# A change to a kernel

A Trainium2 kernel in raw Bass. Each change is traced through the code before it is run; then its result is given, and at the end why.

## The inputs

From the reference program:

~~~python
D_MODEL = 2048
BATCH = 1
SEQ = 512
DEPTH = 1
DEC_BATCH = 8
DEC_SEQ = 1
PAST_LEN = 4096
PAGE_SIZE = 128
GROUP_WIDTH = D_MODEL // 4
SSD_WIDTH = GROUP_WIDTH
SSD_HEAD_DIM = 64
SSD_HEADS = SSD_WIDTH // SSD_HEAD_DIM
SSD_GROUPS = 2
SSD_STATE = 64
SSD_CONV = 4
SSD_CHUNK = 128
XBC_WIDTH = SSD_WIDTH + 2 * SSD_GROUPS * SSD_STATE
S5_WIDTH = GROUP_WIDTH
S5_CH = 16
S5_GROUPS = S5_WIDTH // S5_CH
S5_STATE = 64
SC_WIDTH = GROUP_WIDTH
SC_CONV = 3
POOL_WIDTH = GROUP_WIDTH
POOL_WINDOWS = (2, 4, 8, 16)
POOL_GROUP = POOL_WIDTH // len(POOL_WINDOWS)
POOL_HIST = max(POOL_WINDOWS) - 1
N_MEM = 256
XA_HEADS = 4
XA_HEAD_DIM = D_MODEL // XA_HEADS
D_FF = 4 * D_MODEL
EPS = 1e-6
IN_SPLIT_SIZES = (SSD_WIDTH, XBC_WIDTH, SSD_HEADS, S5_WIDTH, SC_WIDTH, SC_WIDTH, SC_WIDTH, POOL_WIDTH)
IN_WIDTH = sum(IN_SPLIT_SIZES)
kernel_name = 'hymba_ssd_s5_conv_pool_step'
~~~

The reference program's inputs, by name, type and shape:

~~~text
x_prompt: float32 [1, 512, 2048]
x_sample: float32 [8, 1, 2048]
mem_prompt: float32 [1, 256, 2048]
state_ssd_conv: float32 [1, 8, 3, 768]
state_ssd: float32 [1, 8, 8, 64, 64]
state_s5_re: float32 [1, 8, 32, 64]
state_s5_im: float32 [1, 8, 32, 64]
state_sconv: float32 [1, 8, 2, 512]
state_pool: float32 [1, 8, 15, 512]
cache_mem_k: float32 [1, 8, 256, 4, 512]
cache_mem_v: float32 [1, 8, 256, 4, 512]
norm_mix_g: float32 [1, 2048]
w_in: float32 [1, 2048, 3848]
ssd_conv_w: float32 [1, 4, 768]
ssd_conv_b: float32 [1, 768]
ssd_dt_bias: float32 [1, 8]
ssd_a_log: float32 [1, 8]
ssd_d: float32 [1, 8]
s5_lam_re: float32 [1, 32, 64]
s5_lam_im: float32 [1, 32, 64]
s5_log_dt: float32 [1, 32]
s5_b_re: float32 [1, 32, 64, 16]
s5_b_im: float32 [1, 32, 64, 16]
s5_c_re: float32 [1, 32, 16, 64]
s5_c_im: float32 [1, 32, 16, 64]
s5_d: float32 [1, 512]
s5_w_glu: float32 [1, 512, 512]
s5_b_glu: float32 [1, 512]
sc_conv_w: float32 [1, 3, 512]
pool_w: float32 [1, 4, 128, 128]
pool_scale: float32 [1, 512]
mix_out_g: float32 [1, 2048]
w_out: float32 [1, 2048, 2048]
norm_xa_g: float32 [1, 2048]
norm_mem_g: float32 [1, 2048]
w_q: float32 [1, 2048, 2048]
w_k: float32 [1, 2048, 2048]
w_v: float32 [1, 2048, 2048]
w_o: float32 [1, 2048, 2048]
norm_mlp_g: float32 [1, 2048]
w_up: float32 [1, 2048, 8192]
w_down: float32 [1, 8192, 2048]
final_norm_g: float32 [2048]
~~~

## The kernel

This version passes the check below. Parts that the changes do not touch are left out, as marked.

~~~python
from contextlib import ExitStack
import numpy as np
import concourse.bass as bass
from concourse import mybir
from concourse.alu_op_type import AluOpType as ALU
F32 = mybir.dt.float32
F32R = mybir.dt.float32r
ACT = mybir.ActivationFunctionType
AX = mybir.AxisListType
P = 128
D = 2048
KT = D // P
SEQ = 512
# ... lines 14 to 19 stand in the diff
DFF = 4 * D
EPS = 1e-6
NH = 8
HD = 64
CH = 128
NC = SEQ // CH
NST = 16
# ... lines 27 to 43 left out
NCH = SEQ // LC
# ... lines 45 to 49 left out
FIRST = (0, 2, 1, 3)
# ... lines 51 to 75 left out
    def __call__(self, ins, sem=None):
        sem = sem or self.own
        ins.then_inc(sem, 1)
        self.n[sem] = self.n.get(sem, 0) + 1
        at = self.n[sem]
# ... lines 81 to 91 left out
def build(nc, io, consts_ap, outs):
# ... lines 93 to 95 left out
    xscr = nc.dram_tensor("xscr", [P, KT, TOK], F32, kind="Internal").ap()
# ... lines 97 to 102 left out
    R_H = base
    R_A = R_H + KT * TOK * 4
    R_B = R_A + 2 * KT * TOK * 4
    R_W = R_B + 2 * KT * TOK * 4
    R_S = R_W + 10 * 4096
    here = {"at": R_S}
    def at(name, shape, off, dt=F32):
        return nc.alloc_sbuf_tensor_at(name, shape, dt, offset=off)
    def small(name, shape, dt=F32):
        n = 4
        for s in shape[1:]:
            n *= s
        t = at(name, shape, here["at"], dt)
        here["at"] += (n + 31) // 32 * 32
        assert here["at"] <= 229344, here["at"]
        return t
    ctx = ExitStack()
    with ctx:
        def sem(name):
            return ctx.enter_context(nc.semaphore(name))
        h = at("h", [P, KT, TOK], R_H)
        xT = at("xT", [P, KT, TOK], R_H)
        y = at("y", [P, KT, TOK], R_H)
        LO = KT * TOK * 4
        xh = at("xh", [P, KT, TOK], R_A, F32R)
        xl = at("xl", [P, KT, TOK], R_A + LO, F32R)
# ... lines 129 to 139 left out
        raw = at("raw", [P, 2, 1024], R_W)
        whi = at("whi", [P, 4, 1024], R_W + 8192, F32R)
        wlo = at("wlo", [P, 4, 1024], R_W + 8192 + 16384, F32R)
        xnat = at("xnat", [P, 5, D], R_B)
        mnat = at("mnat", [P, 2, D], R_B + 32768)
        msq = at("msq", [P, D], R_B + 24576)
# ... lines 146 to 151 stand in the diff
        plnat = at("plnat", [NS * PH, GW], R_H + 16640 + 5120)
        memh = at("memh", [P, KT, NMEM], R_B, F32R)
        meml = at("meml", [P, KT, NMEM], R_B + 16384, F32R)
        dte = at("dte", [NH, 3, TOK], R_H + 16640)
# ... lines 156 to 175 left out
        turn = at("turn", [P, 2, NST, NCH], R_H + 23808)
# ... lines 177 to 224 left out
        idn = small("idn", [P, P])
        ones = small("ones", [P, P])
        causal = small("causal", [P, P])
        mks = small("mks", [P, 112])
        gains = small("gains", [P, 6, KT])
# ... lines 230 to 233 left out
        dtb = small("dtb", [NH, 4])
        rB = small("rB", [P, TOK])
        po = at("po", [P, XAD], here["at"])
        ssq = small("ssq", [P, TOK])
# ... lines 238 to 247 stand in the diff
        plS = small("plS", [P, 4, NS])
        h0 = small("h0", [P, 2, NST, NS])
        sde = small("sde", [NH, 8])
        scn = small("scn", [P, 4, 10])
        cvt = small("cvt", [P, 6, 11])
        plt = small("plt", [P, 4, 23])
        s5o = small("s5o", [P, 2, NS + 1, NST])
        rmem = small("rmem", [P, 8])
# ... lines 256 to 261 stand in the diff
        prs = small("prs", [NS, NMEM])
        selq = small("selq", [48, NS], F32R)
        ssc = small("ssc", [P, 2, NS])
        rT = small("rT", [P, 8])
# ... lines 266 to 269 left out
        aux = ctx.enter_context(nc.psum_tensor("aux", [P, 4, 512], F32))
        s = Signals()
        s.cst_in = sem("cst_in")
        s.gain_in = sem("gain_in")
# ... lines 274 to 284 left out
        s.xs_st = sem("xs_st")
        s.raw0 = sem("raw0")
        s.raw1 = sem("raw1")
        s.w_hi = sem("w_hi")
        s.w_lo = sem("w_lo")
        s.pe_unit = sem("pe_unit")
        s.tile_free = sem("tile_free")
        s.x_tr = sem("x_tr")
        s.x_ev = sem("x_ev")
        s.split_hi = sem("split_hi")
        s.split_lo = sem("split_lo")
        s.sq_done = sem("sq_done")
        s.ss_done = sem("ss_done")
# ... lines 298 to 305 stand in the diff
        s.st_ev = sem("st_ev")
# ... lines 307 to 313 stand in the diff
        s.s5_ask = sem("s5_ask")
        s.s5_mm = sem("s5_mm")
# ... lines 316 to 345 left out
        s.cst2_in = sem("cst2_in")
# ... lines 347 to 426 left out
        s.pool_own = sem("pool_own")
        raw_rdy = (s.raw0, s.raw1)
        x_in = (s.x_in0, s.x_in1, s.x_in2, s.x_in3)
# ... lines 430 to 436 left out
        def halves(t):
            return t.rearrange("p (a b) -> p a b", a=2)
# ... lines 439 to 463 left out
        ctx.enter_context(nc.allow_non_contiguous_dma(reason="small parameters and states"))
        block = ctx.enter_context(nc.Block())
# ... lines 466 to 479 stand in the diff
                                            C_U5 + P * (slot // 2):C_U5 + P * (slot // 2) + P]).then_inc(raw_rdy[pos % 2], 16)
            def load(T, slot, src, shape):
                sp.wait_ge(s.w_hi, 4 * T + (slot - 1))
                sp.wait_ge(s.w_lo, 4 * T + (slot - 1))
                dst = raw[:, slot % 2, :].rearrange("p (k n) -> p k n", n=shape)
                sp.dma_start(dst, src).then_inc(raw_rdy[slot % 2], 16)
# ... lines 486 to 490 left out
            def dma(out, in_, sm):
                sp.dma_start(out, in_).then_inc(sm, 16)
# ... lines 493 to 502 stand in the diff
            dma(dwt[:], kp(io["w_in"])[:, :, C_DT:C_DT + NH], s.cst2_in)
            dma(dtb[:, 0:1], io["ssd_dt_bias"].rearrange("(h a) -> h a", a=1), s.cst2_in)
            dma(dtb[:, 1:2], io["ssd_a_log"].rearrange("(h a) -> h a", a=1), s.cst2_in)
# ... lines 506 to 509 left out
            sp.wait_ge(s.s5_y, 4)
            for i in range(2):
                sp.dma_start(mnat[:, i, :], io["mem"][P * i:P * i + P, :]).then_inc(s.mem_in, 16)
# ... lines 513 to 521 left out
            def load_piece(hd, i):
                n = 16 * hd + i
                kv, b = i // NS, i % NS
                if n >= 4:
                    j = n - 4
                    if (j % 16) < NS:
                        sp.wait_ge(s.ss_ev, NS * (j // 16) + j % 16 + 1)
                    else:
                        sp.wait_ge(s.spv, 2 * (j // 16) + (j % 16 - NS) // 4 + 1)
                else:
                    sp.wait_ge(s.split_lo, 32 + 16)
                src = io["cache_k" if kv == 0 else "cache_v"][b].rearrange("(m p) n -> p m n", p=P)
                sp.dma_start(piece[:, n % 4, :, :], src[:, :, XAD * hd:XAD * hd + XAD]).then_inc(pc_in[n % 4], 16)
# ... lines 535 to 573 left out
            for c in range(4):
                sp.wait_ge(s.f_nat, taken(5 * c + 5, True))
                sp.wait_ge(s.f_dve, taken(5 * c + 5, False))
# ... lines 577 to 579 left out
            sp.wait_ge(s.out_st, 16 * N_OUT)
        @block.gpsimd
        def _(pool):
            step = Steps(pool, s.pool_own)
            def lo_unit(T, slot):
                pool.wait_ge(s.w_hi, 4 * T + slot + 1)
                pool.tensor_tensor(wlo[:, slot, :], raw[:, slot % 2, :], whi[:, slot, :].bitcast(F32),
                                   ALU.subtract).then_inc(s.w_lo, 1)
            def lo_first(pos):
                pool.wait_ge(s.w_hi, pos + 1)
                pool.tensor_tensor(wlo[:, FIRST[pos], :], raw[:, pos % 2, :], whi[:, FIRST[pos], :].bitcast(F32),
                                   ALU.subtract).then_inc(s.w_lo, 1)
# ... lines 592 to 605 stand in the diff
                    pool.wait_ge(s.s5_dv, 1)
                else:
# ... lines 608 to 623 left out
            for k in range(12):
                pool.wait_ge(s.oh_hi, k + 1)
                pool.tensor_tensor(ol[:, k, :], q[:, k, :], oh[:, k, :].bitcast(F32), ALU.subtract).then_inc(s.oh_lo, 1)
# ... lines 627 to 629 left out
        def _(act):
            step = Steps(act, s.act_own)
            def hi_units(first, last, T0=T_KV):
                for g in range(first, last):
# ... lines 634 to 636 left out
                    act.activation(whi[:, slot, :], raw[:, slot % 2, :], ACT.Copy).then_inc(s.w_hi, 1)
            def hi_first(pos):
                act.wait_ge(raw_rdy[pos % 2], 16 * (pos // 2 + 1))
                act.activation(whi[:, FIRST[pos], :], raw[:, pos % 2, :], ACT.Copy).then_inc(s.w_hi, 1)
            def hi_turn(T):
                hi_slots(T, range(4))
            def hi_slots(T, slots):
                for slot in slots:
                    act.wait_ge(raw_rdy[slot % 2], 32 * T + 16 * (slot // 2 + 1))
                    act.wait_ge(s.pe_unit, 4 * T + (slot - 3))
                    act.activation(whi[:, slot, :], raw[:, slot % 2, :], ACT.Copy).then_inc(s.w_hi, 1)
# ... lines 648 to 657 stand in the diff
                rows(20 + 16 * i, 16, io[g].rearrange("(i h) n -> i (h n)", h=2))
            rows(52, 24, io["ssd_conv_w"].rearrange("j (k p) -> (j k) p", p=P))
            rows(76, 6, io["ssd_conv_b"].rearrange("(k p) -> k p", p=P))
# ... lines 661 to 672 stand in the diff
                act.wait_ge(s.row_tr, 2)
                t = lin[:, 2, 0:106]
                for out, src in ((s5p[:, 5, :], t[:, 0:16]), (c4[:, 0, :], t[:, 16:20]),
                                 (s5p[:, 3:5, :].rearrange("p a b -> p (a b)"), t[:, 20:52]),
                                 (cvw[:].rearrange("p k j -> p j k"), t[:, 52:76].rearrange("p (j k) -> p j k", j=4)),
                                 (cvb[:], t[:, 76:82]),
# ... lines 679 to 701 stand in the diff
            def turned(t):
                return t.rearrange("p (j k) -> p k j", j=LC)
            def lanes(t):
                return t.rearrange("(g c) n -> c g n", c=16)
            def turn_u(f):
# ... lines 707 to 709 left out
                step(act.activation(turned(up[:, f % 2, 0:SEQ]), chunked(u5[:, f, 0:SEQ]), ACT.Copy))
                step(act.activation(up[:, f % 2, SEQ:TOK], u5[:, f, SEQ:TOK], ACT.Copy))
# ... lines 712 to 727 stand in the diff
            dma(scnat[:], io["state_sconv"], s.st_in)
            dma(plnat[:], io["state_pool"], s.st_in)
            act.wait_ge(s.s5_ask, 1)
            act.activation(s5p[:, 5, :], s5p[:, 5, :], ACT.Exp).then_inc(s.s5_act, 1)
            act.wait_ge(s.s5_ask, 2)
# ... lines 733 to 748 stand in the diff
            def s5_weights(f):
                act.wait_ge(s.s5_mm, mm_n(f, 1))
                for c in range(2):
                    act.activation(etw[:, c, :, :].rearrange("p a b -> p (a b)"), aux[:, c, :], ACT.Copy).then_inc(s.s5_ac, 1)
                act.wait_ge(s.s5_mm, mm_n(f, 2))
                act.wait_ge(s.fp_st, 16 * (f + 1))
                act.activation(fw[:], aux[:, 2, 0:P], ACT.Copy).then_inc(s.s5_ac, 1)
# ... lines 756 to 761 left out
            def s5_rows_out(f):
                if f >= 1:
                    act.wait_ge(s.ys_st, 144 * f)
                for i in range(2):
                    act.wait_ge(s.s5_mm, mm_n(f, 4 + i))
                    act.activation(yc[:, i:8:2, :], aux[:, 2 + i, 0:4 * NY].rearrange("p (a b) -> p a b", a=4),
                                   ACT.Copy).then_inc(s.s5_ac, 1)
# ... lines 769 to 782 left out
            def mem_rows(g):
                for k in range(4 * g, 4 * g + 4):
                    act.wait_ge(s.mem_tr, k + 1)
                    act.activation(memh[:, k, :], aux[:, k % 4, 0:NMEM], ACT.Copy,
                                   scale=gains[:, 3, k:k + 1]).then_inc(s.mem_hi, 1)
            def store_tile(t):
                act.wait_ge(s.tile_free, t + 1)
# ... lines 790 to 805 stand in the diff
                    if n == 51:
# ... lines 807 to 809 left out
                        act.activation(rmem[:, 2:4], rmem[:, 2:4], ACT.Sqrt).then_inc(s.mem_r, 1)
# ... lines 811 to 859 left out
            act.activation(cvt[:], xb[:, :, SEQ:SEQ + 11], ACT.Copy).then_inc(s.tails, 1)
# ... lines 861 to 910 left out
            def pool_tail(i):
                act.activation(plt[:, i, :], pu[:, i % 2, SEQ:PH + TOK], ACT.Copy).then_inc(s.tails, 1)
# ... lines 913 to 929 left out
            def norm_squares(j, ready, count):
                act.wait_ge(ready, count)
                for i in range(4):
                    act.wait_ge(s.ss_done, KT + 4 * j + max(i - 1, 0))
                    act.activation((sqt, hsq)[i % 2][:], y[:, 4 * NORM_ORDER[j] + i, :], ACT.Square).then_inc(s.sq_done, 1)
# ... lines 935 to 978 left out
            def mix_hi(k):
                act.activation(mixh[:, k, :], y[:, k, :], ACT.Copy).then_inc(s.split_hi, 1)
# ... lines 981 to 996 left out
            act.wait_ge(s.split_lo, KT + 8)
            dma(h[:, 8:16, :], xscr[:, 8:16, :], s.h_in)
            act.wait_ge(s.split_lo, KT + 12)
# ... lines 1000 to 1002 left out
            act.wait_ge(s.split_lo, 2 * KT)
# ... lines 1004 to 1016 left out
            def residual_pair(m, n, t, mo, g):
                for i in range(2):
                    act.wait_ge(s.tile_free, t + (i + 1))
                    act.wait_ge(s.ss_done, n + i)
                    src = flat(h)[:, bass.ds(TOK * (m + i), TOK)]
                    act.activation(flat(mo)[:, bass.ds(TOK * (m + i), TOK)], src, ACT.Copy,
                                   scale=gains[:, g, bass.ds(m + i, 1)]).then_inc(s.split_hi, 1)
                    act.activation(sqt[:], src, ACT.Square).then_inc(s.sq_done, 1)
# ... lines 1025 to 1036 left out
            def o_hi(first, last):
                for k in range(first, last):
                    act.activation(oh[:, k, :], q[:, k, :], ACT.Copy).then_inc(s.oh_hi, 1)
            for hd in range(XAH):
# ... lines 1041 to 1045 left out
                for tt in range(4):
# ... lines 1047 to 1050 left out
                    act.activation(pr[:], aux[:, 2, 0:NMEM], ACT.Exp, scale=SCALE,
                                   bias=smx[:, 1:2], accum_out=smx[:, 2:3]).then_inc(s.p_exp, 1)
# ... lines 1053 to 1063 left out
                act.activation(prs[:], aux[0:NS, 2, 0:NMEM], ACT.Exp, scale=SCALE, bias=smx[0:NS, 5:6],
                               accum_out=smx[0:NS, 6:7]).then_inc(s.sp_exp, 1)
# ... lines 1066 to 1070 left out
            for k in range(12, KT):
                act.wait_ge(s.o_ev, k + 1)
                act.activation(oh[:, k, 0:SEQ], q[:, k, 0:SEQ], ACT.Copy).then_inc(s.oh_hi, 1)
            act.wait_ge(s.so_ev, XAH)
            act.activation(oh[:, 12:KT, SEQ:TOK], q[:, 12:KT, SEQ:TOK], ACT.Copy).then_inc(s.oh_hi, 1)
# ... lines 1076 to 1079 left out
            def up_pair(c, p):
                hi_turn(16 * c + p + (T_MLP + 1))
                for i in range(2):
                    act.wait_ge(s.tile_free, 32 * c + 2 * p + (O_MLP + i + 1))
                    step(act.activation(hsq[:], upr[:], ACT.Square), s.up_sq)
                    act.activation(fh[:, bass.ds(2 * p + i, 1), :], hsq[:], ACT.Copy).then_inc(s.hid_hi, 1)
# ... lines 1086 to 1099 left out
            def last_pair(p):
                for i in range(2):
                    act.wait_ge(s.tile_free, 2 * p + (O_MLP + 32 * (N_CHUNK - 1) + 16 + i + 1))
                    act.wait_ge(s.ss_done, 2 * p + (4 * KT + i))
                    act.activation(sqt[:], flat(h)[:, bass.ds(TOK * (2 * p + i), TOK)], ACT.Square).then_inc(s.sq_done, 1)
# ... lines 1105 to 1108 left out
            act.wait_ge(s.inv_done, 8)
            act.activation(rT[:, 0:5], rT[:, 0:5], ACT.Sqrt).then_inc(s.r_ready, 1)
            act.wait_ge(s.r_ready, 8)
            for m, (c, t) in enumerate(turned_units):
                if by_act(m):
                    n = P if t < 4 else NS
                    act.wait_ge(s.f_tr, m + 1)
                    act.activation(ynat[0:n, t, 512 * c:512 * c + 512], turned_bank(m)[0:n, :], ACT.Copy,
                                   scale=rT[0:n, t:t + 1]).then_inc(s.f_nat, 1)
        @block.tensor
        def _(pe):
            step = Steps(pe, s.pe_own)
            def out_unit(T, i, half, t, hi, lo, ready, order):
# ... lines 1122 to 1124 left out
                pe.wait_ge(s.w_lo, 4 * T + slot + 1)
# ... lines 1126 to 1142 left out
            def token_sums(n, count):
                pe.wait_ge(s.ss_done, count)
# ... lines 1145 to 1147 left out
                mm.then_inc(s.stat_mm, 1)
            def token_spread(n):
                pe.wait_ge(s.r_ready, n + 1)
# ... lines 1151 to 1154 left out
                mm.then_inc(s.stat_mm, 1)
            def statistics(n, count, bank):
                pe.wait_ge(s.ss_done, count)
                for f in range(2):
                    mm = pe.matmul(aux[:, bank + f, 0:HALF], ones[:], ssq[:, HALF * f:HALF * f + HALF],
                                   start=True, stop=True)
                mm.then_inc(s.stat_mm, 1)
            pe.wait_ge(s.cst_in, 16)
            pe.wait_ge(s.gain_in, 16 * 8)
            pe.transpose(lin[:, 0, 0:96], grow[:], idn[0:96, 0:96]).then_inc(s.row_tr, 1)
# ... lines 1165 to 1181 stand in the diff
                    pe.wait_ge(s.w_lo, 2)
                if kk == 8:
                    pe.wait_ge(s.w_lo, 4)
                if kk >= 0:
                    pe.wait_ge(s.split_lo, kk + 1)
                    for i in range(2):
# ... lines 1188 to 1190 left out
                        for part, (w, m) in enumerate(((wh, xh), (wh, xl), (wl, xh))):
                            for f in range(2):
                                mm = pe.matmul(lin[:, 2 * i + f, 0:HALF], w, m[:, kk, HALF * f:HALF * f + HALF],
                                               start=(kk == 0 and part == 0), stop=(kk == KT - 1 and part == 2))
                        if kk == 7 and i == 0:
# ... lines 1196 to 1209 stand in the diff
                pe.wait_ge(s.pool_own, 1 + 6 * (f + 1))
                pe.wait_ge(s.s5_dv, dv_n(f, 1))
# ... lines 1212 to 1249 left out
            def kv_units(first, last):
                for g in range(first, last):
# ... lines 1252 to 1255 left out
                    pe.wait_ge(s.w_lo, 4 * T_KV + g + 1)
                    for j in range(2):
                        kk = 2 * u + j
# ... lines 1259 to 1264 left out
            def keys(hd):
                pe.wait_ge(s.kh_in, 16 * hd + 16)
                if hd == 0:
                    pe.wait_ge(s.inv_done, 6)
# ... lines 1269 to 1275 left out
            def o_part(i, half, first, last):
                slot = i + 2 * half
                if first % 8 == 0:
                    pe.wait_ge(s.w_lo, 4 * T_O + slot + 1)
# ... lines 1280 to 1298 left out
            def attention(hd):
# ... lines 1300 to 1388 left out
                else:
                    keys(hd + 1)
# ... lines 1391 to 1400 stand in the diff
                pe.transpose(aux[:, 0, 144 + 16 * i:160 + 16 * i], scnat[:, P * i:P * i + P], idn[0:16, 0:16])
            for i in range(4):
                pe.matmul(aux[:, 0, 208 + 8 * i:216 + 8 * i], plnat[:, P * i:P * i + P],
                          mks[0:NS * PH, 16 + 8 * i:24 + 8 * i], start=True, stop=True)
            for c in range(2):
                for st in range(NST):
                    mm = pe.transpose(aux[:, 1, 128 * c + 8 * st:128 * c + 8 * st + 8],
# ... lines 1408 to 1414 stand in the diff
                    mm = pe.transpose(aux[:, c, P * f:P * f + P], cexp[:, c, f, :, :].rearrange("p a b -> p (a b)"), idn[:])
            mm.then_inc(s.s5_mm, 1)
# ... lines 1417 to 1594 left out
            def final_sums():
                pe.wait_ge(s.ss_done, 5 * KT)
# ... lines 1597 to 1599 left out
                mm.then_inc(s.stat_mm, 1)
# ... lines 1601 to 1617 left out
        def _(v):
            step = Steps(v, s.dve_own)
            def tt(out, a, b, op, sm=None):
                step(v.tensor_tensor(out, a, b, op), sm)
            def ts(out, a, s1, s2=None, op0=ALU.mult, op1=None, sm=None):
                if op1 is None:
                    step(v.tensor_scalar(out, a, s1, None, op0), sm)
                else:
                    step(v.tensor_scalar(out, a, s1, s2, op0, op1), sm)
            def stt(out, a, sc, b, op0, op1, sm=None):
                step(v.scalar_tensor_tensor(out=out, in0=a, scalar=sc, in1=b, op0=op0, op1=op1), sm)
            def cp(out, a, sm=None):
                step(v.tensor_copy(out, a), sm)
            def inverse(n, width, bank):
                v.wait_ge(s.stat_mm, stat_n(n))
                ts(halves(rB[:]), aux[:, bank:bank + 2, 0:HALF], 1.0 / width, EPS, ALU.mult, ALU.add)
                step(v.reciprocal(rB[:], rB[:]), s.inv_done)
            def token_inverse(n):
                v.wait_ge(s.stat_mm, stat_n(n))
                ts(rT[:, 0:4], aux[:, 3, 64:68], 1.0 / GW, EPS, ALU.mult, ALU.add)
# ... lines 1638 to 1658 stand in the diff
                    out = u5[:, t, :]
                elif t < 6:
                    out = (sqt[:], ssq[:])[t % 2]
                else:
                    if t >= 8:
                        v.wait_ge(pj[t % 2], 16 * ((t - 4) // 2))
                    out = stg[:, t % 2, :]
                tt(halves(out), lin_tile(t % 2), halves(rB[:]), ALU.mult, s.tile_free)
            evict_u(0)
            evict_u(1)
            step(v.memset(uc[:].rearrange("p a b -> p (a b)"), 0.0), s.pair_ev)
            step(v.memset(hc[:].rearrange("p a b c -> p (a b c)"), 0.0))
# ... lines 1671 to 1676 stand in the diff
            for k in range(9):
                ts(ang[:, 3, k, :], sm[:, 1, :], float(2 ** k))
# ... lines 1679 to 1698 left out
            tt(sm[:, 5, :], sm[:, 5, :], sm[:, 2, :], ALU.mult)
            tt(sm[:, 6, :], s5p[:, 2, :], lr, ALU.mult)
# ... lines 1701 to 1707 stand in the diff
            for (x1, x2, op), out in (((fr, fi, ALU.subtract), 0), ((fi, fr, ALU.add), 1)):
                tt(btmp[:, 0, :, :], br, x1, ALU.mult)
                tt(btmp[:, 1, :, :], bi, x2, ALU.mult)
                tt(b2[:, out, :, :], btmp[:, 0, :, :], btmp[:, 1, :, :], op)
                for hh in range(2):
                    ts(bexp[:, out, :, hh, :], b2[:, out, :, :], mks[:, 2 + hh:3 + hh])
# ... lines 1714 to 1722 stand in the diff
                for k in range(steps):
                    n = 1 << k
                    c = ang[:, 2, k0 + k, :].unsqueeze(2).to_broadcast([P, NST, n])
                    sn = ang[:, 1, k0 + k, :].unsqueeze(2).to_broadcast([P, NST, n])
                    r, i = tabl[:, 0, :, 0:n], tabl[:, 1, :, 0:n]
                    t = etmp[:, :, 0:n]
                    tt(tabl[:, 0, :, n:2 * n], r, c, ALU.mult)
                    tt(t, i, sn, ALU.mult)
                    tt(tabl[:, 0, :, n:2 * n], tabl[:, 0, :, n:2 * n], t, ALU.subtract)
                    tt(tabl[:, 1, :, n:2 * n], r, sn, ALU.mult)
                    tt(t, i, c, ALU.mult)
                    tt(tabl[:, 1, :, n:2 * n], tabl[:, 1, :, n:2 * n], t, ALU.add)
# ... lines 1735 to 1750 left out
                tt(t, i, pr_, ALU.mult)
                tt(apow[:, 1, :, n:2 * n], apow[:, 1, :, n:2 * n], t, ALU.add)
# ... lines 1753 to 1761 stand in the diff
            cp(scS[:].rearrange("p a b -> p (a b)"), aux[:, 0, 144:208])
            cp(plS[:].rearrange("p a b -> p (a b)"), aux[:, 0, 208:240])
            cp(h0[:].rearrange("p c a b -> p (c a b)"), aux[:, 1, 0:256], s.st_ev)
            v.wait_ge(s.s5_mm, 1)
            for hh in range(2):
                r = slice(64 * hh, 64 * hh + 64)
                src = aux[r, 0:2, :].rearrange("p c (i h k) -> p c i h k", h=2, k=16)[:, :, :, hh, :]
                cp(c2[r, :, :, :], src, s.s5_dv if hh else None)
# ... lines 1770 to 1781 stand in the diff
                tt(o0, xr, zr, ALU.mult)
# ... lines 1783 to 1826 left out
            def s5_y(f):
                v.wait_ge(s.y5_in, 16 * f + 16)
                jk, kj = "p (j k) -> p k j", "p (k j) -> p k j"
                stt(y[:, 4 + f, 0:SEQ].rearrange(kj, j=LC), u5[:, f, 0:SEQ].rearrange(kj, j=LC), c4[:, 1, f:f + 1],
                    y5[:, 0:SEQ].rearrange(jk, j=LC), ALU.mult, ALU.add)
                stt(y[:, 4 + f, SEQ:TOK], u5[:, f, SEQ:TOK], c4[:, 1, f:f + 1], y5[:, SEQ:TOK],
# ... lines 1833 to 1839 stand in the diff
                    v.wait_ge(s.mem_hi, k + 1)
                    stt(meml[:, k, :], aux[:, k % 4, 0:NMEM], gains[:, 3, k:k + 1], memh[:, k, :].bitcast(F32),
                        ALU.mult, ALU.subtract, s.mem_lo)
# ... lines 1843 to 1852 left out
            def softplus(part):
# ... lines 1854 to 1866 left out
                if part == 3:
                    tt(dt, dt, z, ALU.mult)
                    ts(dtr[:], dtr[:], 0.0, None, ALU.max)
# ... lines 1870 to 1875 stand in the diff
                    s5_weights(S5_C.index(n - 1) + 1)
# ... lines 1877 to 1932 left out
            src = aux[:, 0, 0:128].rearrange("p (c j h) -> p c j h", c=NC, j=4)
# ... lines 1934 to 1950 left out
            def pool_rows(i, w):
# ... lines 1952 to 1956 left out
                src, dst = u, a
                for d in range(i + 1):
                    sh, lo = 1 << d, PH - (w - (2 << d))
                    tt(dst[:, lo:n], src[:, lo:n], src[:, lo - sh:n - sh], ALU.add)
                    src, dst = dst, (b if dst is a else a)
# ... lines 1962 to 1978 left out
            def norm_sum(j):
                if j > 0:
                    v.wait_ge(s.stat_mm, stat_n(j))
                for i in range(4):
                    v.wait_ge(s.sq_done, KT + 4 * j + i + 1)
# ... lines 1984 to 1987 left out
            def norm_apply(j):
                v.wait_ge(s.stat_mm, stat_n(j + 1) + 1)
# ... lines 1990 to 2059 left out
            v.wait_ge(s.y_mm, NH + 1)
# ... lines 2061 to 2065 left out
            def mix_lo(n):
                k = OUT_ORDER[n]
                v.wait_ge(s.split_hi, KT + n + 1)
# ... lines 2069 to 2088 left out
            def residual_pair(T, m, n, lo, g, done=(2, 4), final=False):
                for i in range(2):
# ... lines 2091 to 2094 left out
                    if lo is not None:
                        v.wait_ge(s.split_hi, n + (i + 1))
# ... lines 2097 to 2116 left out
            def split_samples(hd):
                src = q[:, 4 * hd:4 * hd + 4, SEQ:TOK].unsqueeze(2).to_broadcast([P, 4, 2, NS])
# ... lines 2119 to 2268 left out
def kernel(**inputs):
# ... lines 2270 to 2272 left out
    arrays, io = {}, {}
    for name, shape in _IN.items():
        a = np.ascontiguousarray(inputs[name]).reshape(shape)
        arrays["in_" + name] = a
        io[_SHORT.get(name, name)] = nc.dram_tensor("in_" + name, shape, mybir.dt.from_np(a.dtype), kind="ExternalInput").ap()
# ... lines 2278 to 2283 left out
~~~

## The check

Each version is built for the chip and then run in the instruction-level simulator with its race detector on. The run must end, and the outputs must be finite and agree with the reference within bounds. A version can fail by a data race, a semaphore race, a deadlock, NaN or inf, wrong values, a read of memory that it has not written, or a refusal by the build. The simulator fills memory that was never written with NaN and refuses most reads of bytes that still belong to an earlier tile.

## Change 1, to the kernel above

~~~diff
--- before.py
+++ after.py
@@ -14,6 +14,7 @@
 NS = 8
 TOK = SEQ + NS
 HALF = TOK // 2
+LAST = SEQ - HALF - P
 NMEM = 256
 GW = 512
 GT = GW // P
@@ -146,6 +147,9 @@
         grow = at("grow", [6 * KT, P], R_B + 57344)
         prow = at("prow", [106, P], R_B + 57344 + 512)
         pair2 = at("pair2", [20, 2], R_B + 57344 + 1024)
+        xsq = at("xsq", [P, 2, 512], R_B + 41088)
+        xsr = at("xsr", [P, 4, 512], R_B + 45184)
+        dw32 = at("dw32", [P, KT, 32], R_B + 63712)
         s5nat = at("s5nat", [NS, 2, D], R_H)
         cvnat = at("cvnat", [24, 768], R_H + 16640)
         scnat = at("scnat", [16, GW], R_H + 16640 + 3072)
@@ -238,10 +242,9 @@
         SQT = here["at"]
         sqt = small("sqt", [P, TOK])
         upr = at("upr", [P, TOK], here["at"])
+        dtp = at("dtp", [P, TOK], here["at"])
         dtr = small("dtr", [NH, TOK])
         dwt = small("dwt", [P, KT, NH])
-        dwh = small("dwh", [P, KT, NH], F32R)
-        dwl = small("dwl", [P, KT, NH], F32R)
         DEAD = here["at"]
         convS = small("convS", [P, 6, 24])
         scS = small("scS", [P, 4, 16])
@@ -256,6 +259,7 @@
         s5p = small("s5p", [P, 8, NST])
         smx = small("smx", [P, 16])
         hsq = at("hsq", [P, TOK], here["at"])
+        xss = at("xss", [P, 5, 4], here["at"])
         xrow = at("xrow", [40, 384], here["at"])
         yrow = at("yrow", [NS, GW], here["at"])
         pr = small("pr", [P, NMEM])
@@ -298,8 +302,7 @@
         s.stat_mm = sem("stat_mm")
         s.inv_done = sem("inv_done")
         s.r_ready = sem("r_ready")
-        s.dt_hi = sem("dt_hi")
-        s.dt_lo = sem("dt_lo")
+        s.dt_w = sem("dt_w")
         s.dt_mm = sem("dt_mm")
         s.dt_ev = sem("dt_ev")
         s.st_tr = sem("st_tr")
@@ -307,7 +310,7 @@
         s.mem_tr = sem("mem_tr")
         s.mem_hi = sem("mem_hi")
         s.mem_lo = sem("mem_lo")
-        s.mem_sq = sem("mem_sq")
+        s.row_sq = sem("row_sq")
         s.mem_inv = sem("mem_inv")
         s.mem_r = sem("mem_r")
         s.s5_act = sem("s5_act")
@@ -466,14 +469,17 @@
         @block.sync
         def _(sp):
             def load_tokens(c):
-                sp.dma_start(xnat[:, 0:4, 512 * c:512 * c + 512],
-                             io["x_prompt"].rearrange("(t p) n -> p t n", p=P)[:, :, 512 * c:512 * c + 512]).then_inc(x_in[c], 16)
+                w = slice(512 * c, 512 * c + 512)
+                sp.dma_start(xnat[:, 0:2, w], io["x_prompt"][0:2 * P, w].rearrange("(t p) n -> p t n", p=P)).then_inc(x_in[c], 16)
+                sp.dma_start(xnat[:, 2, w], io["x_prompt"][HALF:HALF + P, w]).then_inc(x_in[c], 16)
+                sp.dma_start(xnat[0:LAST, 3, w], io["x_prompt"][HALF + P:SEQ, w]).then_inc(x_in[c], 16)
             load_tokens(0)
-            sp.dma_start(xnat[0:NS, 4, :], io["x_sample"]).then_inc(x_in[0], 16)
+            sp.dma_start(xnat[0:4, 4, :], io["x_prompt"][2 * P:HALF, :]).then_inc(x_in[0], 16)
+            sp.dma_start(xnat[32:32 + NS, 4, :], io["x_sample"]).then_inc(x_in[0], 16)
             def load_first(pos):
                 if pos >= 2:
                     sp.wait_ge(s.w_hi, pos - 1)
-                    sp.wait_ge(s.w_lo, pos - 1)
+                    sp.wait_ge(s.w_lo, 2)
                 slot = FIRST[pos]
                 sp.dma_start(raw[:, pos % 2, :].rearrange("p (k n) -> p k n", n=P),
                              kp(io["w_in"])[:, 8 * (slot % 2):8 * (slot % 2) + 8,
@@ -493,10 +499,10 @@
             load_first(0)
             load_first(1)
             load_tokens(1)
+            load_tokens(2)
+            load_tokens(3)
             load_first(2)
             load_first(3)
-            load_tokens(2)
-            load_tokens(3)
             dma(ones[:], consts_ap[:, 128:256], s.cst2_in)
             dma(causal[:], consts_ap[:, 256:384], s.cst2_in)
             dma(mks[:], consts_ap[:, 384:496], s.cst2_in)
@@ -592,14 +598,9 @@
             def lo_turn(T):
                 for slot in range(4):
                     lo_unit(T, slot)
-            step(pool.memset(ssq[:], 0.0))
-            lo_first(0)
-            lo_first(1)
-            for k in range(KT):
-                pool.wait_ge(s.sq_done, k + 1)
-                step(pool.tensor_tensor(ssq[:], ssq[:], sqt[:], ALU.add), s.ss_done)
-                if k < 2:
-                    lo_first(2 + k)
+            step(pool.memset(dw32[:].rearrange("p k n -> p (k n)"), 0.0))
+            for pos in (0, 2, 3):
+                lo_first(pos)
             def input_weights(f):
                 w = slice(4 * f, 4 * f + 4)
                 if f == 0:
@@ -648,10 +649,10 @@
             def dma(out, in_, sm):
                 act.dma_start(out, in_).then_inc(sm, 16)
             dma(idn[:], consts_ap[:, 0:128], s.cst_in)
+            dma(pair2[0:16, :], io["s5_log_dt"].rearrange("(i h) -> i h", h=2), s.gain_in)
+            dma(pair2[16:20, :], io["ssd_d"].rearrange("(i h) -> i h", h=2), s.gain_in)
             for i, g in enumerate(("norm_mix_g", "mix_out_g", "norm_xa_g", "norm_mem_g", "norm_mlp_g", "final_norm_g")):
                 dma(grow[KT * i:KT * i + KT, :], io[g].rearrange("(k p) -> k p", p=P), s.gain_in)
-            dma(pair2[0:16, :], io["s5_log_dt"].rearrange("(i h) -> i h", h=2), s.gain_in)
-            dma(pair2[16:20, :], io["ssd_d"].rearrange("(i h) -> i h", h=2), s.gain_in)
             def rows(at_, n, src):
                 dma(prow[at_:at_ + n, :], src, s.par_in)
             for i, g in enumerate(("s5_lam_re", "s5_lam_im")):
@@ -661,12 +662,22 @@
             rows(82, 12, io["sc_conv_w"].rearrange("j (k p) -> (j k) p", p=P))
             for i, g in enumerate(("s5_d", "s5_b_glu", "pool_scale")):
                 rows(94 + 4 * i, 4, io[g].rearrange("(k p) -> k p", p=P))
-            def split_tile(n, k, src, g):
-                act.activation(mov[n // KT][:, k, :], src, ACT.Copy, scale=gains[:, g, k:k + 1]).then_inc(s.split_hi, 1)
-                if n >= 1:
-                    act.wait_ge(s.ss_done, n)
-                act.activation(sqt[:], src, ACT.Square).then_inc(s.sq_done, 1)
-            mov = {0: xh}
+            def x_hi(k):
+                act.wait_ge(s.x_tr, k + 1)
+                act.activation(halves(xh[:, k, :]), aux[:, 2 * (k % 2):2 * (k % 2) + 2, 0:HALF], ACT.Copy,
+                               scale=gains[:, 0, k:k + 1]).then_inc(s.split_hi, 1)
+            def x_squares(m):
+                c, t = m // 4, m % 4
+                w, n = slice(512 * c, 512 * c + 512), (LAST if t == 3 else P)
+                if t == 0:
+                    act.wait_ge(x_in[c], 16 * (5 if c == 0 else 3))
+                if m >= 2:
+                    act.wait_ge(s.sq_done, m - 1)
+                act.activation(xsq[0:n, m % 2, :], xnat[0:n, t, w], ACT.Square,
+                               accum_out=xss[0:n, t, c:c + 1]).then_inc(s.sq_done, 1)
+                if t == 3:
+                    for r in (slice(0, 4), slice(32, 32 + NS)):
+                        act.activation(xsr[r, c, :], xnat[r, 4, w], ACT.Square, accum_out=xss[r, 4, c:c + 1]).then_inc(s.row_sq, 1)
             act.wait_ge(s.row_tr, 1)
             step(act.activation(gains[:].rearrange("p a b -> p (a b)"), lin[:, 0, 0:96], ACT.Copy))
             def parameters():
@@ -679,23 +690,30 @@
                                  (scw[:].rearrange("p k j -> p j k"), t[:, 82:94].rearrange("p (j k) -> p j k", j=3)),
                                  (c4[:, 1:4, :].rearrange("p a b -> p (a b)"), t[:, 94:106])):
                     act.activation(out, src, ACT.Copy).then_inc(s.par_ev, 1)
-            parameters()
-            for k in range(KT):
-                for pos in ((0, 1), (2,), (3,))[k] if k < 3 else ():
-                    hi_first(pos)
-                if k == 12:
-                    act.wait_ge(s.cst2_in, 96)
-                    act.activation(dwh[:], dwt[:], ACT.Copy).then_inc(s.dt_hi, 1)
-                act.wait_ge(s.x_ev, k + 1)
-                split_tile(k, k, xT[:, k, :], 0)
-            act.wait_ge(s.x_ev, KT)
-            dma(xscr, xT[:], s.xs_st)
             def root(n):
                 act.wait_ge(s.inv_done, n + 1)
-                t = rT[:, 0:5] if 1 <= n <= 4 else rB[:]
+                t = rT[:, 0:5] if n <= 4 else rB[:]
                 act.activation(t, t, ACT.Sqrt).then_inc(s.r_ready, 1)
-            hi_slots(1, (0,))
-            root(0)
+            hi_first(0)
+            hi_first(1)
+            for k in range(KT):
+                x_hi(k)
+                if k == 0:
+                    parameters()
+                if 1 <= k <= 8:
+                    x_squares(2 * k - 2)
+                    x_squares(2 * k - 1)
+                if k in (4, 5):
+                    hi_first(k - 2)
+                if k % 4 == 3 and k < 15:
+                    act.wait_ge(s.x_ev, k + 1)
+                    dma(xscr[:, k - 3:k + 1, :], xT[:, k - 3:k + 1, :], s.xs_st)
+                if k == 11:
+                    root(0)
+                if k == 13:
+                    hi_slots(1, (0,))
+            act.wait_ge(s.x_ev, KT)
+            dma(xscr[:, 12:16, :], xT[:, 12:16, :], s.xs_st)
             hi_slots(1, (1, 2, 3))
             def chunked(t):
                 return t.rearrange("p (k j) -> p k j", j=LC)
@@ -712,16 +730,19 @@
                 dma(su[f], up[:, f % 2, :], s.su_st)
             turn_u(0)
             turn_u(1)
+            hi_slots(2, (0,))
             act.wait_ge(s.pair_ev, 2)
             dma(fpad.rearrange("f p n -> p f n")[:, :, 0:112], uc[:].rearrange("p a b -> p (a b)")[:, 0:448].rearrange("p (f n) -> p f n", f=4), s.fp_st)
             act.wait_ge(s.x_tr, KT)
+            act.wait_ge(s.sq_done, KT)
+            act.wait_ge(s.row_sq, 8)
             for i, g in enumerate(("s5_b_re", "s5_b_im")):
                 dma(bnat[:, i, :, :], io[g].rearrange("(i h) n k -> (h n) i k", h=2), s.s5_in)
             for i, g in enumerate(("s5_c_re", "s5_c_im")):
                 dma(cnat[:, i, :, :], io[g].rearrange("(f g) k n -> (g k) f n", f=4), s.s5_in)
-            act.wait_ge(s.xs_st, 16)
-            act.wait_ge(s.ss_done, KT)
-            act.wait_ge(s.split_lo, KT)
+            hi_slots(2, (1,))
+            act.wait_ge(s.xs_st, 64)
+            act.wait_ge(s.dt_mm, 1)
             for i, g in enumerate(("state_s5_re", "state_s5_im")):
                 dma(s5nat[:, i, :], io[g], s.st_in)
             dma(cvnat[:], io["state_ssd_conv"], s.st_in)
@@ -733,16 +754,20 @@
             act.activation(s5p[:, 0, :], sm[:, 0, :], ACT.Exp).then_inc(s.s5_act, 1)
             for i in range(3):
                 act.activation(sm[:, 10 + i, :], sm[:, 0, :], ACT.Exp, scale=float(2 << i)).then_inc(s.s5_act, 1)
+            hi_slots(2, (2,))
             act.wait_ge(s.s5_ask, 3)
             act.activation(ang[:, 1, :, :], ang[:, 0, :, :], ACT.Sin).then_inc(s.s5_act, 1)
             act.activation(ang[:, 2, :, :], ang[:, 0, :, :], ACT.Sin, scale=0.5).then_inc(s.s5_act, 1)
-            hi_turn(2)
             turn_u(2)
+            hi_slots(2, (3,))
             turn_u(3)
+            hi_slots(3, (0,))
             act.wait_ge(s.su_st, 64)
             act.wait_ge(s.fp_st, 16)
             su2 = su.rearrange("f p n -> (f p) n")
             for i in range(LC):
+                if i == 4:
+                    hi_slots(3, (1,))
                 dma(uc[16 * i:16 * i + 16, :, 0:NCH], lanes(su2)[:, :, NCH * (LC - 1 - i):NCH * (LC - i)], s.uc_in)
             dma(uc[112:128, :, NCH + 1:NY], lanes(su2)[:, :, SEQ:TOK], s.uc_in)
             dma(uc[0:16, :, NY:NU], lanes(su2)[:, :, SEQ:TOK], s.uc_in)
@@ -790,16 +815,17 @@
                 src = stg[:, t % 2, :] if t >= 6 else (sqt[:], ssq[:])[t % 2]
                 dma(uscr[in_row(t):in_row(t) + P, :], src, pj[t % 2])
             def hi_s5(T):
-                for slot in range(4):
+                for slot in range(2 if T == 3 else 0, 4):
                     n = 4 * (T - 2) + slot
                     hi_slots(T, (slot,))
-                    if n % 2 == 1:
+                    if n % 2 == 1 or n == 6:
                         store_tile(2 + (n - 1) // 2)
                     s5_act(n - 3)
                     if n == 48:
                         act.wait_ge(s.mem_in, 32)
+                        step.n[s.row_sq] = 8
                         for i in range(2):
-                            step(act.activation(msq[:], mnat[:, i, :], ACT.Square, accum_out=rmem[:, i:i + 1]), s.mem_sq)
+                            step(act.activation(msq[:], mnat[:, i, :], ACT.Square, accum_out=rmem[:, i:i + 1]), s.row_sq)
                         mem_rows(0)
                     if n == 50:
                         mem_rows(1)
@@ -1165,17 +1191,29 @@
             for k in range(KT + 2):
                 if k < KT:
                     if k % 4 == 0:
-                        pe.wait_ge(x_in[k // 4], 16 if k else 32)
+                        pe.wait_ge(x_in[k // 4], 48 if k else 80)
                     if k == 2:
                         pe.wait_ge(s.par_in, 16 * N_ROWS)
                         pe.wait_ge(s.pair_ev, 1)
                         pe.transpose(lin[:, 2, 0:106], prow[:], idn[0:106, 0:106]).then_inc(s.row_tr, 1)
                     if k >= 2:
-                        pe.wait_ge(s.x_ev, k - 1)
-                    b = 2 * (k % 2)
-                    for i in range(4):
-                        pe.transpose(aux[:, b, P * i:P * i + P], xnat[:, i, P * k:P * k + P], idn[:])
-                    pe.transpose(aux[:, b + 1, 0:NS], xnat[0:NS, 4, P * k:P * k + P], idn[0:NS, 0:NS]).then_inc(s.x_tr, 1)
+                        pe.wait_ge(s.split_lo, k - 1)
+                    b, w = 2 * (k % 2), slice(P * k, P * k + P)
+                    pe.transpose(aux[:, b, 0:P], xnat[:, 0, w], idn[:])
+                    pe.transpose(aux[:, b, P:2 * P], xnat[:, 1, w], idn[:])
+                    pe.transpose(aux[:, b, 2 * P:HALF], xnat[0:4, 4, w], idn[0:4, 0:4])
+                    pe.transpose(aux[:, b + 1, 0:P], xnat[:, 2, w], idn[:])
+                    pe.transpose(aux[:, b + 1, P:P + LAST], xnat[0:LAST, 3, w], idn[0:LAST, 0:LAST])
+                    pe.transpose(aux[:, b + 1, P + LAST:HALF], xnat[32:32 + NS, 4, w], idn[32:32 + NS, 32:32 + NS]).then_inc(s.x_tr, 1)
+                if k == KT:
+                    pe.wait_ge(s.r_ready, 1)
+                    pe.wait_ge(s.split_lo, KT - 1)
+                    for o, r, t in ((aux[:, 0, 0:P], slice(0, P), 0), (aux[:, 0, P:2 * P], slice(0, P), 1),
+                                    (aux[:, 0, 2 * P:HALF], slice(0, 4), 4), (aux[:, 1, 0:P], slice(0, P), 2),
+                                    (aux[:, 1, P:P + LAST], slice(0, LAST), 3),
+                                    (aux[:, 1, P + LAST:HALF], slice(32, 32 + NS), 4)):
+                        mm = pe.matmul(o, rT[r, t:t + 1].to_broadcast([r.stop - r.start, P]), idn[r, r], start=True, stop=True)
+                    mm.then_inc(s.stat_mm, 1)
                 kk = k - 2
                 if kk == 0:
                     pe.wait_ge(s.par_ev, 7)
@@ -1196,14 +1234,13 @@
                             mm.then_inc(s.pe_unit, 1)
                         if kk == 15:
                             mm.then_inc(s.pe_unit, i + 1)
-            pe.wait_ge(s.cst2_in, 96)
-            statistics(0, KT, 2)
-            pe.wait_ge(s.dt_lo, 1)
-            for kk in range(KT):
-                for n, (w, m) in enumerate(((dwh, xh), (dwh, xl), (dwl, xh))):
-                    for f in range(2):
-                        mm = pe.matmul(aux[0:NH, f, 0:HALF], w[:, kk, :], m[:, kk, HALF * f:HALF * f + HALF],
-                                       start=(kk == 0 and n == 0), stop=(kk == KT - 1 and n == 2))
+            pe.wait_ge(s.dt_w, 1)
+            for i in range(4):
+                for f in range(2):
+                    for j in range(4):
+                        kk = 4 * i + j
+                        mm = pe.matmul(aux[32 * j:32 * j + 32, 2 + f, 0:HALF], dw32[:, kk, :], xT[:, kk, HALF * f:HALF * f + HALF],
+                                       start=(i == 0), stop=(i == 3))
             mm.then_inc(s.dt_mm, 1)
             pair(1, 2, xh, xl)
             def s5_weights(f):
@@ -1391,10 +1428,15 @@
                 sample_values(1)
             def w_in_unit(n):
                 out_unit(2 + n // 4, n // 2 % 2, n % 2, 4 + n // 2, xh, xl, None, range(KT))
-            for n in range(4):
+            w_in_unit(0)
+            pe.wait_ge(s.dt_ev, 1)
+            pe.wait_ge(s.cst2_in, 96)
+            for f in range(2):
+                mm = pe.matmul(aux[0:NH, 2 + f, 0:HALF], mks[:, 4:12], dtp[:, HALF * f:HALF * f + HALF], start=True, stop=True)
+            mm.then_inc(s.dt_mm, 1)
+            for n in range(1, 4):
                 w_in_unit(n)
             pe.wait_ge(s.st_in, 80)
-            pe.wait_ge(s.dt_ev, 1)
             for i in range(6):
                 pe.transpose(aux[:, 0, 24 * i:24 * i + 24], cvnat[:, P * i:P * i + P], idn[0:24, 0:24])
             for i in range(4):
@@ -1408,7 +1450,7 @@
                                       s5nat[:, c, P * st:P * st + P], idn[0:NS, 0:NS])
             mm.then_inc(s.st_tr, 1)
             pe.wait_ge(s.s5_ask, 4)
-            pe.wait_ge(s.inv_done, 1)
+            pe.wait_ge(s.dt_ev, 2)
             pe.wait_ge(s.st_ev, 1)
             for c in range(2):
                 for f in range(4):
@@ -1638,21 +1680,29 @@
                 ts(rT[0:NS, 4:5], aux[0:NS, 3, 68:69], 1.0 / GW, EPS, ALU.mult, ALU.add)
                 step(v.reciprocal(rT[:, 0:5], rT[:, 0:5]), s.inv_done)
             v.wait_ge(s.gain_in, 16 * 8)
+            step(v.memset(xss[:].rearrange("p t c -> p (t c)"), 0.0))
             cp(prow[0:20, :].rearrange("r (h n) -> r h n", h=2), pair2[:].unsqueeze(2).to_broadcast([20, 2, 64]), s.pair_ev)
-            for k in range(KT + 1):
-                if k < KT:
-                    v.wait_ge(s.x_tr, k + 1)
-                    cp(xT[:, k, 0:SEQ], aux[:, 2 * (k % 2), :])
-                    cp(xT[:, k, SEQ:TOK], aux[:, 2 * (k % 2) + 1, 0:NS], s.x_ev)
-                if k >= 1:
-                    v.wait_ge(s.split_hi, k)
-                    stt(xl[:, k - 1, :], xT[:, k - 1, :], gains[:, 0, k - 1:k], xh[:, k - 1, :].bitcast(F32),
-                        ALU.mult, ALU.subtract, s.split_lo)
-            step.n[s.ss_done] = KT
-            v.wait_ge(s.dt_hi, 1)
-            tt(dwl[:], dwt[:], dwh[:].bitcast(F32), ALU.subtract, s.dt_lo)
-            inverse(0, D, 2)
-            v.wait_ge(s.r_ready, 1)
+            v.wait_ge(s.w_hi, 2)
+            v.tensor_tensor(wlo[:, FIRST[1], :], raw[:, 1, :], whi[:, FIRST[1], :].bitcast(F32), ALU.subtract).then_inc(s.w_lo, 1)
+            for k in range(KT):
+                src = aux[:, 2 * (k % 2):2 * (k % 2) + 2, 0:HALF]
+                v.wait_ge(s.x_tr, k + 1)
+                cp(halves(xT[:, k, :]), src, s.x_ev)
+                v.wait_ge(s.split_hi, k + 1)
+                stt(halves(xl[:, k, :]), src, gains[:, 0, k:k + 1], halves(xh[:, k, :].bitcast(F32)),
+                    ALU.mult, ALU.subtract, s.split_lo)
+                if k == 9:
+                    v.wait_ge(s.sq_done, KT)
+                    v.wait_ge(s.row_sq, 8)
+                    step(v.tensor_reduce(rT[:, 0:5], xss[:], AX.X, ALU.add))
+                    ts(rT[:, 0:5], rT[:, 0:5], 1.0 / D, EPS, ALU.mult, ALU.add)
+                    step(v.reciprocal(rT[:, 0:5], rT[:, 0:5]), s.inv_done)
+                if k == 12:
+                    v.wait_ge(s.cst2_in, 96)
+                    v.wait_ge(s.pool_own, 1)
+                    tt(dw32[:, :, 0:NH], dwt[:], gains[:, 0, :].unsqueeze(2).to_broadcast([P, KT, NH]), ALU.mult, s.dt_w)
+            v.wait_ge(s.stat_mm, 1)
+            cp(halves(rB[:]), aux[:, 0:2, 0:HALF])
             def evict_u(t):
                 v.wait_ge(s.pe_unit, 2 * t + 2)
                 if t < 4:
@@ -1671,6 +1721,9 @@
             v.wait_ge(s.cst2_in, 96)
             v.wait_ge(s.par_ev, 7)
             step(v.tensor_copy(sm[:, 23, :], s5p[:, 5, :]), s.s5_ask)
+            v.wait_ge(s.dt_mm, 1)
+            cp(halves(dtp[:]), aux[:, 2:4, 0:HALF], s.dt_ev)
+            evict_u(2)
             v.wait_ge(s.s5_act, 1)
             tt(sm[:, 0, :], s5p[:, 3, :], s5p[:, 5, :], ALU.mult, s.s5_ask)
             tt(sm[:, 1, :], s5p[:, 4, :], s5p[:, 5, :], ALU.mult)
@@ -1701,7 +1754,7 @@
             tt(sm[:, 7, :], sm[:, 4, :], li, ALU.mult)
             tt(sm[:, 6, :], sm[:, 6, :], sm[:, 7, :], ALU.subtract)
             tt(sm[:, 6, :], sm[:, 6, :], sm[:, 2, :], ALU.mult)
-            evict_u(2)
+            evict_u(3)
             v.wait_ge(s.s5_in, 64)
             fr, fi = (sm[:, i, :].unsqueeze(2).to_broadcast([P, NST, 16]) for i in (5, 6))
             br, bi = bnat[:, 0, :, :], bnat[:, 1, :, :]
@@ -1714,9 +1767,9 @@
             for c in range(2):
                 ts(cexp[:, c, :, :, :], cnat[:, c, :, :].unsqueeze(2).to_broadcast([P, 4, 2, 64]), -1.0 if c else 1.0,
                    sm=s.s5_ask if c else None)
-            evict_u(3)
-            v.wait_ge(s.dt_mm, 1)
-            tt(halves(dtr[:]), aux[0:NH, 0:2, 0:HALF], halves(rB[0:NH, :]), ALU.mult, s.dt_ev)
+            v.wait_ge(s.dt_mm, 2)
+            tt(halves(dtr[:]), aux[0:NH, 2:4, 0:HALF], halves(rB[0:NH, :]), ALU.mult, s.dt_ev)
+            evict_u(4)
             def doubling(tabl, k0, steps):
                 step(v.memset(tabl[:, 0, :, 0:1], 1.0))
                 step(v.memset(tabl[:, 1, :, 0:1], 0.0))
@@ -1753,9 +1806,6 @@
             for i in range(2):
                 cp(apow[:, i, :, LC], sm[:, 17 + i, :])
             cp(s5p[:, 6, :], sm[:, 12, :])
-            v.wait_ge(s.xs_st, 16)
-            doubling(turn, 3, 6)
-            evict_u(4)
             evict_u(5)
             v.wait_ge(s.st_tr, 1)
             cp(convS[:].rearrange("p a b -> p (a b)"), aux[:, 0, 0:144])
@@ -1770,12 +1820,13 @@
             so = s5o[:, :, 0:NS, :].rearrange("p c b i -> p c i b")
             sa, st_ = (s5p[:, 1 + i, :].unsqueeze(2).to_broadcast([P, NST, NS]) for i in range(2))
             t = etmp[:, :, 0:NS]
-            tt(so[:, 0], h0[:, 0, :, :], sa, ALU.mult)
-            tt(t, h0[:, 1, :, :], st_, ALU.mult)
-            tt(so[:, 0], so[:, 0], t, ALU.subtract)
-            tt(so[:, 1], h0[:, 0, :, :], st_, ALU.mult)
-            tt(t, h0[:, 1, :, :], sa, ALU.mult)
-            tt(so[:, 1], so[:, 1], t, ALU.add)
+            def state_steps():
+                tt(so[:, 0], h0[:, 0, :, :], sa, ALU.mult)
+                tt(t, h0[:, 1, :, :], st_, ALU.mult)
+                tt(so[:, 0], so[:, 0], t, ALU.subtract)
+                tt(so[:, 1], h0[:, 0, :, :], st_, ALU.mult)
+                tt(t, h0[:, 1, :, :], sa, ALU.mult)
+                tt(so[:, 1], so[:, 1], t, ALU.add)
             def product(out, x, z, shape, m, signs, sm):
                 (xr, xi), (zr, zi) = x, z
                 o0, o1 = out
@@ -1833,7 +1884,7 @@
                     ALU.mult, ALU.add, s.s5_y)
             def mem_rows(g):
                 if g == 0:
-                    v.wait_ge(s.mem_sq, 2)
+                    v.wait_ge(s.row_sq, 10)
                     ts(rmem[:, 2:4], rmem[:, 0:2], 1.0 / D, EPS, ALU.mult, ALU.add)
                     step(v.reciprocal(rmem[:, 2:4], rmem[:, 2:4]), s.mem_inv)
                 for k in range(4 * g, 4 * g + 4):
@@ -1870,6 +1921,11 @@
                     stt(dtr[:], dt, 2.0, dtr[:], ALU.mult, ALU.add)
             s5_weights(0)
             for n in range(4, 52):
+                if n == 5:
+                    v.wait_ge(s.xs_st, 64)
+                    doubling(turn, 3, 6)
+                if n == 8:
+                    state_steps()
                 if n in S5_B:
                     s5_states(S5_B.index(n))
                 if n - 1 in S5_C[0:3]:
~~~

### Trace

1. Hunks in order.
 - Constants and tiles: `LAST` = 512 − 260 − 128 = 124. New tiles are `xsq`, `xsr`, `dw32`, `dtp`, `xss`; `dwh` and `dwl` go.
 - Semaphores: `dt_hi`/`dt_lo` become `dt_w`, `mem_sq` becomes `row_sq`.
 - SP: the token loads split at row 260; `load_first` waits `w_lo` 2; loads are reordered.
 - Pool: the memset and 16-trip sum into `ssq` go; a `dw32` memset and `lo_first` for 0, 2, 3 come.
 - ACT: `split_tile` is replaced by `x_hi` and `x_squares`; `xscr` stores become four; `hi_slots` moves.
 - PE: transposes fill two 260-column banks, `rT` is spread by matmul, and dt takes two steps through `dtp`.
 - DVE: one `wlo` unit, `xl` straight from PSUM, `rT`, `dw32`, `dtp`; `step.n[s.ss_done] = KT` goes; `turn` and the state steps move later.

2. Space. `xnat` ends at R_B + 5·2048·4 = 40960. `xsq` is 41088 to 45184, `xsr` 45184 to 53376, `grow` starts at 57344, `pair2` ends by 58376. `dw32` is 63712 to 65760, and R_B holds 2·16·520·4 = 66560. `dtp` is 2080 bytes and `dtr` reserves 520·4 = 2080, so it covers exactly `dtr`. The small area shrinks by 1024. No overlap appears among the printed names.

3. Token loads. Does each wait count every DMA? `load_tokens(0)` gives 3·16, rows 256 to 259 and the samples two more: 80. PE waits `48 if k else 80`, ACT waits 16·5 or 16·3. All full totals. Columns: bank b holds 128 + 128 + 4 = 260, bank b+1 holds 128 + 124 + 8 = 260. Closed.

4. `w_lo` has two writers, Pool and DVE. Can the wait for 2 be met by the wrong pair? Pool's later `lo_first(2)` waits `w_hi` 3, so needs `hi_first(2)`, which needs the second fill of raw0, issued only after `sp.wait_ge(s.w_lo, 2)`. The first two increments are therefore Pool's position 0 and DVE's position 1. Positions 2 and 3 bring it to 4, which PE awaits at kk 8. Closed.

5. Does ACT's early order stall? At k=0 `x_hi(0)` needs `x_tr` 1, then `parameters()` needs `row_tr` 2. PE issues that transpose at k=2, before its wait for `split_lo` 1, after `pair_ev` 1. DVE raises `pair_ev` after the `xss` memset, so the memset also precedes the first `accum_out`. Rows of `xss` never squared hold 0, so `rT` stays finite. Trips k=1 to 8 run m=0 to 15; m=15 brings `sq_done` to 16 and `row_sq` to 8. DVE at k=9 reduces and raises `inv_done` 1; ACT at k=11 takes the root. PE at k=16 waits `r_ready` 1. `hi_slots(1, (0,))` at k=13 waits `pe_unit` 1, raised at kk 7. This stretch progresses.

6. PSUM. PE rewrites banks 2·(k%2) after `split_lo` k−1, which follows DVE's last read and, through `split_hi`, ACT's read. Yet ACT's `x_hi(k)` and DVE's `cp(halves(xT[:, k, :]), src, s.x_ev)` both wait only for `x_tr` k+1 and read the same two banks. Nothing orders the pair. The Trainium skill's PSUM page counts ScalarE-read against VectorE-read on one bank and quadrant as a collision. Whether the check reports read against read is not shown, so this stays a possible conflict.

7. dt path. `dw32` columns 8 to 31 are zeroed by Pool, and DVE waits `pool_own` 1 before filling 0 to 7. The matmuls write 32 partitions at 32j of banks 2 and 3, start at i=0, stop at i=3; each j owns a quadrant, so the PSUM page's clearing by bank and quadrant does not cross groups. All 128 partitions are written before `dtp` is copied. The second matmul waits `dt_ev` 1; `dtr` is written after `dt_mm` 2, when `dtp` has been read. Closed.

8. The removed Pool loop: `step(pool.tensor_tensor(ssq[:], ssq[:], sqt[:], ALU.add), s.ss_done)` ran for k = 0 to 15, so it took `ss_done` to 16. What replaces those increments? `x_squares` raises `sq_done` and `row_sq`; the DVE reduce at k=9 uses the step's own semaphore; the new Pool lines raise `pool_own` and `w_lo`. No added line raises `ss_done`. DVE's `step.n[s.ss_done] = KT` goes as well, so DVE's own count starts at 0.

9. Who still waits on the old base? ACT in `norm_squares`, unchanged: `act.wait_ge(s.ss_done, KT + 4 * j + max(i - 1, 0))`. For j=0, i=0 it wants 16. The square behind it raises `sq_done` to 17. DVE in `norm_sum(0)` waits `s.sq_done, KT + 4 * j + i + 1` = 17 before adding. The line holding that increment is left out, but ACT's wants of 16, 16, 17, 18 for i = 0 to 3 show one increment per addition.

10. Could an unseen, unchanged line supply the 16? The old totals test this. `last_pair` wants 4·16 before its final tiles and `final_sums` wants 5·16 = 80. The groups are input 16, mixer norm 16, and three residual groups of 16, total 80. The input group was Pool's. Without it the sum is 64, so the wait for 80 falls short too. With `ss_done` at 0, ACT waits for 16 before the square, and DVE waits for that square before its first increment: a closed ring. `sq_done` keeps its 16, which does not help.

11. Remaining places. `row_sq`: ACT sets `step.n[s.row_sq] = 8`, and DVE waits 10 for the two memory squares: consistent. `stat_mm`: one increment from the spread matmuls replaces one from the statistics matmuls, so later `stat_n` bases hold. `xs_st` reaches 64 with four stores, and both waits name 64. `turn` overwrites `xT` bytes after `xs_st` 64 and after DVE has passed `dt_mm` 2. Closed.

12. Weighing. The certain fault on every schedule is the lost 16 of `ss_done`: ACT should halt at the first `norm_squares` wait, with DVE and then PE behind it. The unordered ACT and DVE reads of the `aux` banks come earlier in time and would be named first if the detector counts read against read; that is less certain. The forecast is a run that stops with the engines waiting on each other.

Verdict before the run: it deadlocks (chance of passing: 5 in 100).

### Result

The version failed with a data race.

~~~text
PsumBankConflict: PSUM bank conflict (core 0): DVE READ(aux) and the earlier Activation READ(aux) both use PSUM bank 4, partitions 0-31, and nothing orders them: the earlier instruction is Activation instruction #21 and engine DVE is only synchronized with Activation instructions through #20.
Prior Instruction I-1332 : ACT Activation wait:S[x_tr]>=1 out=[dt.float32r@xh_52_set:[[8320, 128], [1, 520]]] in=[dt.float32@aux_set:[[2048, 128], [512, 2], [1, 260]], 0, dt.float32@gains_155_set:[[96, 128], [1, 1]], 0] func=ActivationFunctionType.Copy  update:S[split_hi]++1
Current Instruction I-11872 : DVE TensorCopy wait:S[x_tr]>=1 out=[dt.float32@xT_50_set:[[8320, 128], [1, 520]]] in=[dt.float32@aux_set:[[2048, 128], [512, 2], [1, 260]]]  update:S[x_ev]++1
~~~

## Trying a fix

Step 6 found the reported conflict. I-1332 is ACT's `x_hi(0)` and I-11872 is DVE's `cp` into `xT`; both wait for `x_tr` 1 alone and read one `aux` bank pair, reported at bank 4. ACT's read must come first, by `split_hi`. Steps 8 to 10 found the 16 lost counts of `ss_done`; one DVE instruction has to supply them.

~~~diff
--- before.py
+++ after.py
@@ -1681,5 +1681,7 @@
                 step(v.reciprocal(rT[:, 0:5], rT[:, 0:5]), s.inv_done)
             v.wait_ge(s.gain_in, 16 * 8)
-            step(v.memset(xss[:].rearrange("p t c -> p (t c)"), 0.0))
+            v.memset(xss[:].rearrange("p t c -> p (t c)"), 0.0).then_inc(s.ss_done, KT)
+            v.wait_ge(s.ss_done, KT)
+            step.n[s.ss_done] = KT
             cp(prow[0:20, :].rearrange("r (h n) -> r h n", h=2), pair2[:].unsqueeze(2).to_broadcast([20, 2, 64]), s.pair_ev)
             v.wait_ge(s.w_hi, 2)
@@ -1688,6 +1690,6 @@
                 src = aux[:, 2 * (k % 2):2 * (k % 2) + 2, 0:HALF]
                 v.wait_ge(s.x_tr, k + 1)
+                v.wait_ge(s.split_hi, k + 1)
                 cp(halves(xT[:, k, :]), src, s.x_ev)
-                v.wait_ge(s.split_hi, k + 1)
                 stt(halves(xl[:, k, :]), src, gains[:, 0, k:k + 1], halves(xh[:, k, :].bitcast(F32)),
                     ALU.mult, ALU.subtract, s.split_lo)
~~~

ACT raises `split_hi` k+1 in `x_hi(k)` before it waits for `x_ev` k+1, so the earlier DVE wait makes no ring. `split_lo` already guards PE's rewrite. `ss_done` starts from 16 again, and DVE waits for the memset before `pair_ev`. Risks are a compute increment of 16, where the printed code shows at most 2, and a later fault in the moved `evict_u` or `hi_slots` calls. A pass is more likely than not. Chance of passing: 66 in 100.

The patched version passed the check.

The pass confirms that the two hunks suffice in the simulator; the patched version was not run on a chip. The patch cures the conflict: DVE's copy now waits for the increment that ACT's read raises. "ACT's read must come first" is too strong: a copy first, with `x_hi` waiting for `x_ev`, orders them too. Nor does one DVE instruction "has to supply" the 16; sixteen single increments would do. The `ss_done` hunk was not tested alone, and the need for it rests partly on left-out lines, among them DVE's own increments of `ss_done`.

## Why change 1 failed

The rule is the Trainium skill's, on its PSUM page: two engines on one bank and quadrant need an order, reads against reads included. Before change 1, ACT waited for `x_ev` and read `xT` in SBUF, so only DVE read these banks. A chip would be harmed: the page measured such reads raising `PSUM_COLLISION`, with colliding reads mostly returning wrong data, and both reads start from the same semaphore value.

The trace in hindsight. Step 6 quoted the exact pair and that nothing orders it, then left it as "a possible conflict" because "Whether the check reports read against read is not shown". The page it cites includes reads against reads, and the check reports them. Step 12 then ranked the pair below the `ss_done` stall, although the missing order holds on every schedule and the pair runs at k=0, long before `norm_squares`. That ranking made the forecast a deadlock.

Steps 8 to 10 argue for a second fault from the printed waits and from increments in left-out lines. No run showed it: the check stopped first, and the patched version supplies the 16. Step 2's closing claim that no overlap appears among the printed names is false: `mnat`, R_B + 32768 to 49152, shares bytes with `xsq` and `xsr`, and `xss` starts at the same offset as `hsq`. The run of the patched version reported neither, and `mnat` is loaded only after `s5_y` 4, later than DVE's waits for `sq_done` 16 and `row_sq` 8.

To carry over. When a change lets two engines access one PSUM bank and quadrant, here by moving an engine's input from an SBUF copy to the bank itself, check that waits order the two accesses, directly or through other engines, even if both only read; a shared wait on the producer orders neither.
